# State-space scan and gated short convolution block with residual layer norm

A Trainium2 kernel in raw Bass, and a series of changes to it. Each change is traced through the code, then its result is given.

The kernel projects the tokens with fp32 weights split into a high and a low part: SP loads each weight half, the Scalar engine makes `w_hi`, the Vector engine makes `w_lo`, and TensorE accumulates in two parities of `acc`. Two hardware loops of four blocks interleave these halves with the state-space work, four state pairs to a block. For each pair the Scalar engine evacuates `bu`, Vector and Pool rotate it into a frame, Vector scans it, the result is rotated back into `hst`, and TensorE contracts it in `c_part` while Scalar keeps the final states. Vector also runs the short convolution, the GELU apart from its sigmoid, and the gating products, and a layer norm ends the kernel. Counting semaphores such as `h_ready`, `h_used`, `h_kept`, `half_done` and `dve_step` order the five queues and also consecutive instructions of one engine.

## The inputs

The reference program's inputs, by name, type and shape:

~~~text
x_prompt: float32 [1, 512, 2048]
x_sample: float32 [8, 8, 2048]
state_ssm_re: float32 [1, 8, 64, 64]
state_ssm_im: float32 [1, 8, 64, 64]
state_conv: float32 [1, 8, 2, 1024]
w_in: float32 [1, 2048, 10240]
ssm_a_re: float32 [1, 64, 64]
ssm_a_im: float32 [1, 64, 64]
ssm_log_dt: float32 [1, 64]
ssm_b_re: float32 [1, 64, 64, 16]
ssm_b_im: float32 [1, 64, 64, 16]
ssm_c_re: float32 [1, 64, 16, 64]
ssm_c_im: float32 [1, 64, 16, 64]
ssm_d: float32 [1, 1024]
w_glu: float32 [1, 1024, 1024]
w_out_a: float32 [1, 1024, 2048]
conv_w: float32 [1, 3, 1024]
w_out_c: float32 [1, 1024, 2048]
w_o: float32 [1, 2048, 2048]
ln_g: float32 [1, 2048]
ln_b: float32 [1, 2048]
~~~

## The kernel

This version passes the check below. Parts that the changes do not touch are left out, as marked.

~~~python
import numpy as np
import concourse.bass as bass
import concourse.mybir as mybir
from concourse.alu_op_type import AluOpType as ALU
F32 = mybir.dt.float32
F32R = mybir.dt.float32r
I32 = mybir.dt.int32
ACT = mybir.ActivationFunctionType
P = 128
D_MODEL = 2048
D_SSM = 1024
D_CONV = 1024
SEQ = 512
DEC_B = 8
DEC_T = 8
TOK = SEQ + DEC_B * DEC_T
TH = TOK // 2
KH = 8
KX = D_MODEL // P
NB = D_SSM // P
PAIRS = 32
STATE = 64
GC = 16
FINE = 16
COARSE = SEQ // FINE
SCAN_ENDS = 1 + DEC_B
ALPHA = float(2.0 ** 0.25)
LN_EPS = 1e-5
GELU_C = 0.044715
GELU_S = 2.0 * float(np.sqrt(2.0 / np.pi))
ROT_P = 2 * FINE + 2 * COARSE
C0 = 4 * 2 * 32
H0 = 4 * 2 * DEC_B
HOST_W = C0 + H0 + 1
CONV_W = 3 + 2 * DEC_B
QPAD = SEQ + 2 + DEC_B * (DEC_T + 2)
SETUP = PAIRS + NB * STATE
H_U = 0
H_CONV = H_U + 2 * NB
H_OUTC = H_CONV + 8 * NB
H_GLU = H_OUTC + 3 * KX
H_OUTA = H_GLU + 3 * NB
H_O = H_OUTA + 3 * KX
HALVES = H_O + 2 * KX
S_CONV = NB
S_OUTC = S_CONV + 4 * NB
S_GLU = S_OUTC + 2 * KX
S_OUTA = S_GLU + 2 * NB
S_O = S_OUTA + 2 * KX
POOL_BLOCKS = list(range(2, KX - 1, 3))
DVE_BLOCKS = [n for n in range(KX) if n not in POOL_BLOCKS]
MAGIC = 12582912.0
LOG2E = 1.4426950408889634
LN2_HI = 0.693359375
LN2_LO = -2.12194440e-4
TWO_PI = 2.0 * np.pi
PI_A = 6.28125
PI_B = float(np.float32(np.round((TWO_PI - PI_A) * 2.0 ** 20) / 2.0 ** 20))
PI_C = float(TWO_PI - PI_A - PI_B)
PI_LESS = 3.1415925
U_STORES = 16 * 3
B_STORES = 16 * 2 * 2
CONV_BU, CONV_C = (2, 5, 8, 11), (9, 15)
OUTC_BU, OUTC_C = (1, 3, 5, 7), (8, 11)
CONV_KEEP = (5, 8, 11, 14)
OUTC_KEEP = (4, 6, 8, 10)
class Steps:
    def __init__(self, sem, start=0):
        self.sem, self.base, self.k = sem, start, 0
    def at(self, base):
        self.base, self.k = base, 0
    def mark(self, ins):
        ins.then_inc(self.sem, 1)
        self.k += 1
    def value(self):
        return self.base + self.k
def build(nc, d):
    sb = lambda name, shape, dt=F32: nc.alloc_sbuf_tensor(name, shape, dt)
    sem = nc.alloc_semaphore
    xh = sb("xh", [P, KX, TOK], F32R)
    xl = sb("xl", [P, KX, TOK], F32R)
    w_raw = sb("w_raw", [P, 4, KH * P])
    w_hi = [sb(f"w_hi{i}", [P, KH * P], F32R) for i in range(2)]
    w_lo = [sb(f"w_lo{i}", [P, KH * P], F32R) for i in range(2)]
    conv_par = sb("conv_par", [P, NB, CONV_W])
    mask2 = sb("mask2", [P, 2])
    scan_mask = sb("scan_mask", [P, TOK])
    ones = sb("ones", [P, P])
    ln_par = sb("ln_par", [P, KX, 2])
    last_state = sb("last_state", [P, PAIRS, 2, SCAN_ENDS])
    last_conv = sb("last_conv", [P, NB, SCAN_ENDS, 2])
    base = nc.sbuf_base + (-nc.sbuf_base) % 32
    end = nc.sbuf_usable_end
    class Region:
        def __init__(self, at):
            self.at = at
        def __call__(self, name, shape, dt=F32):
            t = nc.alloc_sbuf_tensor_at(name, shape, dt, offset=self.at)
            self.at += -(-4 * int(np.prod(shape[1:])) // 32) * 32
            assert self.at <= end, (name, self.at, end)
            return t
    c0 = base
    c = Region(c0)
    gated_h = c("gated_h", [P, NB, TOK], F32R)
    gated_l = c("gated_l", [P, NB, TOK], F32R)
    d0 = c.at
# ... lines 107 to 173 left out
    acc = nc.alloc_psum_tensor("acc", [P, 2, 2, 512], F32)
    bu_ps = nc.alloc_psum_tensor("bu_ps", [P, 2, 512], F32)
    y_ps = nc.alloc_psum_tensor("y_ps", [P, 2, 512], F32)
    def halves_of(ps):
        return ps[:, :, 0:TH]
    def two(ap):
        return ap.rearrange("p (t n) -> p t n", t=2)
    u_dram = nc.dram_tensor("u_dram", [NB, P, TOK], F32, kind="Internal").ap()
    u_parts = nc.dram_tensor("u_parts", [NB, 4, 2, 32, TOK], F32, kind="Internal").ap()
    b_parts = nc.dram_tensor("b_parts", [2, NB, P, 2 * P], F32, kind="Internal").ap()
    y_dram = nc.dram_tensor("y_dram", [NB, P, TOK], F32, kind="Internal").ap()
    part_dram = nc.dram_tensor("part_dram", [KX, P, TOK], F32, kind="Internal").ap()
    rot = rot_all[:, :].rearrange("p (b j w) -> p b j w", j=4, w=ROT_P)
    def fine(c, a, b):
        return rot[:, :, :, c * FINE + a:c * FINE + b]
    def coarse(c, a, b):
        return rot[:, :, :, 2 * FINE + c * COARSE + a:2 * FINE + c * COARSE + b]
# ... lines 191 to 269 left out
    def load_half(sp, h, slot, first=False):
        src = d["w"][h]
        if not first:
            v = sp.snap(h - 3) if not isinstance(h, int) else h - 3
            sp.wait_ge(lo_ready, v)
        sp.dma_start(w_raw[:, slot, :], src).then_inc(raw_loaded[slot], 16)
# ... lines 276 to 278 left out
    def _(sp):
# ... lines 280 to 290 left out
        sp.dma_start(conv_par[:, :, :], d["conv_par"]).then_inc(const_loaded, 16)
        sp.dma_start(mask2[:, :], d["mask2"]).then_inc(const_loaded, 16)
        sp.dma_start(scan_mask[:, :], d["scan_mask"]).then_inc(const_loaded, 16)
        sp.dma_start(ln_par[:, :, :], d["ln_par"]).then_inc(const_loaded, 16)
        def phase_u(i, last):
            for l in range(4):
                load_half(sp, i * 4 + (H_U + l + 4), l)
                if l >= 2:
# ... lines 299 to 301 left out
                    sp.wait_ge(u_evac, v)
                    sp.dma_start(dst, u_stage[s][:, :]).then_inc(u_stored[s], 16)
                    parts = [u_parts[i * 2 + s, :, part] for part in range(2)]
                    sp.wait_ge(u_hi_ready, v)
                    sp.dma_start(parts[0], u_hi[s][:, :].bitcast(F32)).then_inc(u_stored[s], 16)
                    sp.wait_ge(u_lo_ready, v)
                    sp.dma_start(parts[1], u_lo[s][:, :].bitcast(F32)).then_inc(u_stored[s], 16)
        with sp.Fori(0, NB // 2 - 1) as i:
            phase_u(i, False)
        def load_block(b):
            a = (d["host_blk"][b], u_dram[b])
            v = sp.snap(b + 1) if not isinstance(b, int) else b + 1
            sp.wait_ge(y_read, v)
            for dst, src in zip((host_blk[:, :], u_blk[:, :]), a):
                sp.dma_start(dst, src).then_inc(blk_loaded, 16)
        def store_y(b):
            dst = y_dram[b]
            v = sp.snap(b + 1) if not isinstance(b, int) else b + 1
            sp.wait_ge(y_made, v)
            sp.dma_start(dst, y_pre[:, :]).then_inc(y_stored, 16)
        def load_pair(b, j):
# ... lines 323 to 330 left out
            for dst, src in zip(to, a):
                sp.dma_start(dst.bitcast(F32), src).then_inc(pair_loaded[j % 2], 16)
        sp.wait_ge(u_stored[0], U_STORES)
        load_block(0)
        phase_u(NB // 2 - 1, True)
        sp.wait_ge(const_loaded, 64)
        for part, (src, ready) in enumerate(((bb_hi, bb_hi_ready), (bb_lo, bb_lo_ready))):
            sp.wait_ge(ready, 2)
            sp.dma_start(b_parts[part, 0], src[:, 0].rearrange("p c g n -> p (c g n)").bitcast(F32))\
              .then_inc(b_stored, 16)
        sp.wait_ge(b_stored, 16 * 2)
        load_pair(0, 0)
        load_pair(0, 1)
        for part, src in enumerate((bb_hi, bb_lo)):
            sp.dma_start(b_parts[part, 1:].rearrange("b p n -> p b n"),
                         src[:, 1:].rearrange("p b c g n -> p b (c g n)").bitcast(F32)).then_inc(b_stored, 16)
        for s in range(2):
            sp.wait_ge(u_stored[s], U_STORES * NB // 2)
        with sp.Fori(0, 4) as i:
            for l in range(16):
                load_half(sp, i * 16 + (H_CONV + l + 4), l % 4)
                if l - 1 in CONV_BU:
                    j = CONV_BU.index(l - 1) + 2
                    if j == 4:
                        sp.wait_ge(b_stored, B_STORES)
                    load_pair(i + j // 4, j % 4)
            load_block(i + 1)
# ... lines 358 to 419 left out
        phase_o(KX // 2 - 1, True)
        sp.wait_ge(h_kept, 2 + PAIRS)
        sp.dma_start(d["out_state"], last_state[:, :, :, :]).then_inc(small_stored, 16)
        sp.wait_ge(conv_last, 2 * NB + 2)
# ... lines 424 to 431 left out
    def _(pe):
# ... lines 433 to 448 left out
        def fresh(par, n):
            if isinstance(n, int) and n == 0:
                return
            pe.wait_ge(acc_free[par], n)
        def x_there(k):
            pe.wait_ge(xl_ready, k + 1)
        def phase_u(i, head):
            for l in range(4):
                if l < 2 and not head:
                    fresh(l, i)
                half(i * 4 + (H_U + l), l, l % 2, xh, xl, (l // 2) * KH, l < 2, l >= 2,
                     per_block=x_there if head and l % 2 == 0 else None)
# ... lines 461 to 472 left out
        def c_part(p, b, j):
            if j == 0:
                pe.wait_ge(c_ready, b + 1)
                pe.wait_ge(y_read, b + 1)
            pe.wait_ge(h_ready, p * 2 + 7)
            for t in range(2):
                for c in range(2):
                    for jj in (j, j + 1):
# ... lines 481 to 483 left out
                        if t == 1 and c == 1:
                            ins.then_inc(h_used, 1)
        with pe.Fori(0, 4) as b:
            for l in range(16):
# ... lines 488 to 545 left out
        def merged_there(k):
            pe.wait_ge(xl_ready, KX + k + 1)
        def sum_features(ps, src):
            for t in range(2):
                ins = pe.matmul(ps[:, t, 0:TH], ones[:, :], src[:, t * TH:(t + 1) * TH], start=True, stop=True)
            return ins
        def sum_pivot():
            pe.wait_ge(ones_ready, 1)
            pe.wait_ge(r_ready, 1)
            sum_features(bu_ps, r_all[:, 0, :]).then_inc(pivot_sum, 1)
# ... lines 556 to 570 left out
    def _(act):
        act.sem_inc(bu_evac, 1)
        act.sem_inc(h_kept, 2)
        def split(h, slot, n, first=False):
            if first:
                act.wait_ge(raw_loaded[slot], 16)
            else:
                act.wait_ge(raw_loaded[slot], n * 16)
            if not (isinstance(h, int) and h < 2):
                act.wait_ge(half_done, h - 1)
            act.activation(w_hi[slot % 2][:, :], w_raw[:, slot, :], ACT.Copy).then_inc(hi_ready, 1)
        def split_next(i, per, h0, l):
            n = h0 + l + 1
            split(i * per + n, n % 4, i * (per // 4) + (n // 4 + 1))
        def evac_sig(dst, h, par, ready, free=True):
            act.wait_ge(half_done, h + 1)
            ins = act.activation(two(dst), halves_of(acc[:, par]), ACT.Sigmoid)
            ins.then_inc(ready, 1)
        def x_high(k):
            act.wait_ge(x_loaded[k if k < 4 else 3 + k // 4], 16)
            act.activation(xh[:, k, :], x_raw[:, k, :], ACT.Copy).then_inc(xh_ready, 1)
        x_high(0)
        split(0, 0, 1, True)
        for k in range(1, KH):
            x_high(k)
        def phase_u(i, head, sines=False, b_high=False):
            for l in range(4):
                split_next(i, 4, H_U, l)
                if head and l < 2:
                    for k in range(4):
                        x_high(KH + 4 * l + k)
                if sines and l == 1:
                    act.wait_ge(sin_in, 1)
                    act.activation(s_s[:, :], s_x[:, :], ACT.Sin).then_inc(sin_out, 1)
                    act.activation(s_c[:, :], s_x[:, :], ACT.Sin, scale=0.5).then_inc(sin_out, 1)
                if b_high and l == 1:
                    act.wait_ge(const_loaded, 64)
                    act.wait_ge(bb_ready, 2)
                    for g in range(2):
                        act.activation(bb_hi[:, :, :, g, :], bb[:, :, :, :], ACT.Copy,
                                       scale=mask2[:, g:g + 1]).then_inc(bb_hi_ready, 1)
                if l >= 2:
                    s = l - 2
                    act.wait_ge(half_done, i * 4 + (l + 1))
                    if head:
                        act.wait_ge(xl_ready, KX)
                    else:
                        act.wait_ge(u_stored[s], i * U_STORES)
                    act.activation(two(u_stage[s][:, :]), halves_of(acc[:, s]), ACT.Copy)\
                       .then_inc(u_evac, 1)
                    act.wait_ge(u_evac, i * 2 + (s + 1))
                    act.sem_inc(acc_free[s], 1)
                    act.activation(u_hi[s][:, :], u_stage[s][:, :], ACT.Copy).then_inc(u_hi_ready, 1)
        phase_u(0, True)
        phase_u(1, False, True)
        phase_u(2, False)
        phase_u(3, False, b_high=True)
        def decay(p, j, b):
            act.wait_ge(table_free, p + 1)
            act.activation(rmask[j % 2][:, :], scan_mask[:, :], ACT.Copy,
                           scale=mag_blk[:, j:j + 1]).then_inc(rmask_ready, 1)
        def evac_bu(p, j, c):
            act.wait_ge(bu_done, p * 2 + (c + 1))
            if c == 0:
                act.wait_ge(h_ready, p * 2 + 1)
            act.activation(two(bu[j % 2][:, c, :]), halves_of(bu_ps), ACT.Copy).then_inc(bu_evac, 1)
        def keep_states(p, j):
            act.wait_ge(h_ready, p * 2 + 5)
            act.activation(last_state[:, p, :, 0:1], hst[j % 2][:, :, SEQ - 1:SEQ], ACT.Copy)
            act.activation(last_state[:, p, :, 1:], hst[j % 2][:, :, SEQ + DEC_T - 1:TOK:DEC_T], ACT.Copy)\
               .then_inc(h_kept, 1)
        def keep_conv(cb):
            act.wait_ge(q_read, cb + 2)
            act.activation(last_conv[:, cb, 0, :], q_pad[:, SEQ:SEQ + 2], ACT.Copy).then_inc(conv_last, 1)
            qs = q_pad[:, SEQ + 2:QPAD].rearrange("p (b t) -> p b t", b=DEC_B)
            act.activation(last_conv[:, cb, 1:, :], qs[:, :, DEC_T:], ACT.Copy).then_inc(conv_last, 1)
        def conv_high(b, q):
            if q == 0:
                for s in range(2):
                    act.wait_ge(u_stored[s], U_STORES * NB // 2)
                act.wait_ge(b_stored, B_STORES)
            act.wait_ge(yc_ready, b * 2 + (q + 1))
            act.activation(gated_h[:, b * 2 + q, :], conv_t[:, :], ACT.Copy).then_inc(gh_ready, 1)
        def gelu_act(b):
            act.wait_ge(y_arg, b + 1)
            act.activation(y_tmp[:, :], y_tmp[:, :], ACT.Sigmoid, scale=GELU_S).then_inc(y_sig, 1)
        with act.Fori(0, 4) as b:
            for l in range(16):
                split_next(b, 16, H_CONV, l)
                if l + 1 in CONV_BU:
                    j = CONV_BU.index(l + 1)
                    if j == 0:
                        act.wait_ge(mag_ready, b + 1)
                    decay(b * 4 + j, j, b)
                if l in CONV_BU:
                    j = CONV_BU.index(l)
                    for c_ in range(2):
                        evac_bu(b * 4 + j, j, c_)
                        if l == 8 and c_ == 0:
                            conv_high(b, 0)
                if l in CONV_KEEP:
                    j = CONV_KEEP.index(l)
                    keep_states(b * 4 + j, j)
                if l % 8 == 1:
                    act.wait_ge(half_done, b * 16 + (H_CONV + l + 1))
                    act.wait_ge(q_read, b * 2 + (l // 8 + 1))
                    act.activation(two(conv_c[:, :]), halves_of(acc[:, 0]), ACT.Copy).then_inc(cc_ready, 1)
                    act.wait_ge(cc_ready, b * 2 + (l // 8 + 1))
                    act.sem_inc(acc_free[0], 1)
                if l % 8 == 5:
                    keep_conv(b * 2 + l // 8)
                if l == 15:
                    gelu_act(b)
                if l % 8 == 7:
                    q = l // 8
                    act.wait_ge(half_done, b * 16 + (H_CONV + l + 1))
                    act.activation(two(gate_t[:, :]), halves_of(acc[:, 1]), ACT.Sigmoid).then_inc(z_sig, 1)
                    if q == 1:
                        conv_high(b, 1)
        with act.Fori(0, 4) as i:
            for l in range(12):
                m = l // 3
                split_next(i, 12, H_OUTC, l)
                if l + 1 in OUTC_BU:
                    j = OUTC_BU.index(l + 1)
                    if j == 0:
                        act.wait_ge(mag_ready, i + 5)
                    decay(i * 4 + (16 + j), j, i)
                if l in OUTC_BU:
                    j = OUTC_BU.index(l)
                    for c_ in range(2):
                        evac_bu(i * 4 + (16 + j), j, c_)
                if l in OUTC_KEEP:
                    j = OUTC_KEEP.index(l)
                    keep_states(i * 4 + (16 + j), j)
                if l % 3 == 1:
                    act.wait_ge(half_done, i * 12 + (H_OUTC + l + 1))
                    act.wait_ge(part_made, i * 4 + m) if m else act.wait_ge(gl_ready, NB)
                    if m == 0:
                        act.wait_ge(acc_free[1], i * 4 + S_OUTC // 2)
                    act.activation(two(gate_t[:, :]), halves_of(acc[:, 0]), ACT.Sigmoid).then_inc(g_sig, 1)
                    act.wait_ge(g_sig, i * 4 + (m + 1))
                    act.sem_inc(acc_free[0], 1)
                if l == 11:
                    gelu_act(i + 4)
        for i in range(2):
            for l in range(12):
                split_next(i, 12, H_GLU, l)
                if i == 0 and l < NB:
                    act.wait_ge(y_loaded[l % 2], 16 * (l // 2 + 1))
                    act.activation(yh[:, l, :], y_in[l % 2][:, :], ACT.Copy).then_inc(yh_ready, 1)
                if l < 8 and l % 2:
                    n = l // 2
                    act.wait_ge(half_done, i * 12 + (H_GLU + l + 1))
                    if i:
                        act.wait_ge(gl_ready, NB + n + 1)
                    act.activation(two(silu_z[n][:, :]), halves_of(acc[:, n % 2]), ACT.Sigmoid)\
                       .then_inc(za_sig, 1)
                if l >= 8:
                    n = l - 8
                    act.wait_ge(half_done, i * 12 + (H_GLU + l + 1))
                    act.activation(two(sig_a[:, :]), halves_of(acc[:, n % 2]), ACT.Sigmoid)\
                       .then_inc(glu_sig, 1)
                    act.wait_ge(glu_sig, i * 4 + (n + 1))
                    act.sem_inc(acc_free[n % 2], 1)
                    act.wait_ge(ya_ready, i * 4 + (n + 1))
                    act.activation(gated_h[:, i * 4 + n, :], y_f[:, :], ACT.Copy).then_inc(gh_ready, 1)
        act.wait_ge(gl_ready, 2 * NB)
        def merged_high(k):
            act.wait_ge(merged_ready, k + 1)
            act.activation(xh[:, k, :], merged[:, k, :], ACT.Copy).then_inc(xh_ready, 1)
        def phase_outa(i, last):
            for l in range(12):
                m = l // 3
                split_next(i, 12, H_OUTA, l)
                if l % 3 == 1:
# ... lines 747 to 749 left out
                    else:
                        act.wait_ge(acc_free[1], i * 4 + S_OUTA // 2)
                    act.activation(two(sig_m[:, :]), halves_of(acc[:, 0]), ACT.Sigmoid).then_inc(ga_sig, 1)
                    act.wait_ge(ga_sig, i * 4 + (m + 1))
                    act.sem_inc(acc_free[0], 1)
# ... lines 755 to 761 left out
        def square(n, s):
            act.wait_ge(d_ready, n + 1)
            act.activation(sq[s][:, :], r_all[:, n, :], ACT.Square).then_inc(sq_ready, 1)
# ... lines 765 to 782 left out
        act.wait_ge(sums_done, 1)
        act.activation(two(mean[:, :]), halves_of(bu_ps), ACT.Copy, scale=1.0 / D_MODEL).then_inc(mean_ready, 1)
        act.wait_ge(var_ready, 1)
        act.activation(rstd[:, :], rstd[:, :], ACT.Sqrt).then_inc(std_ready, 1)
# ... lines 787 to 796 left out
    def _(dve):
        own = Steps(dve_step)
        def link(ins):
            own.mark(ins)
            dve.wait_ge(dve_step, own.value())
        def mark(ins):
            own.mark(ins)
        def split(h, slot):
            dve.wait_ge(hi_ready, h + 1)
            dve.tensor_tensor(w_lo[slot % 2][:, :], w_raw[:, slot, :], w_hi[slot % 2][:, :].bitcast(F32),
                              ALU.subtract).then_inc(lo_ready, 1)
        def split_next(i, per, h0, l):
            n = h0 + l + 1
            split(i * per + n, n % 4)
# ... lines 811 to 817 left out
        def x_low(k):
            dve.wait_ge(xh_ready, k + 1)
            dve.tensor_tensor(xl[:, k, :], x_raw[:, k, :], xh[:, k, :].bitcast(F32), ALU.subtract)\
               .then_inc(xl_ready, 1)
# ... lines 822 to 825 left out
        A_RE, A_IM = a_par[:, 0, :], a_par[:, 1, :]
        def exp_reduce(x, n):
            link(dve.tensor_scalar(s_k[:, 0:n], x, LOG2E, None, ALU.mult))
            link(dve.tensor_scalar(s_k[:, 0:n], s_k[:, 0:n], MAGIC, None, ALU.add))
            link(dve.tensor_scalar(s_k[:, 0:n], s_k[:, 0:n], MAGIC, None, ALU.subtract))
            link(dve.scalar_tensor_tensor(s_f[:, 0:n], s_k[:, 0:n], -LN2_HI, x, ALU.mult, ALU.add))
            link(dve.scalar_tensor_tensor(s_f[:, 0:n], s_k[:, 0:n], -LN2_LO, s_f[:, 0:n], ALU.mult, ALU.add))
        def exp_series(n):
            link(dve.tensor_scalar(s_p[:, 0:n], s_f[:, 0:n], 1.0 / 5040, None, ALU.mult))
            for m in (720, 120, 24, 6, 2, 1):
                link(dve.scalar_tensor_tensor(s_p[:, 0:n], s_p[:, 0:n], 1.0 / m, s_f[:, 0:n], ALU.add, ALU.mult))
# ... lines 837 to 842 left out
        def spread_dt():
            link(dve.tensor_copy(s_dt[:, 0:PAIRS], log_dt[:, 0:PAIRS]))
            link(dve.tensor_copy(s_dt[:, PAIRS:].rearrange("p (b s) -> p b s", b=NB),
                                 log_dt[:, PAIRS:].unsqueeze(2).to_broadcast([P, NB, STATE])))
# ... lines 847 to 879 left out
        def zoh_abs():
            link(dve.reciprocal(s_f[:, ch], s_f[:, ch]))
        def zoh_q(q, x, y, op):
            link(dve.tensor_tensor(q, x, a_re, ALU.mult))
            link(dve.tensor_tensor(s_p[:, ch], y, a_im, ALU.mult))
            link(dve.tensor_tensor(q, q, s_p[:, ch], op))
            link(dve.tensor_tensor(q, q, s_f[:, ch], ALU.mult))
# ... lines 887 to 900 left out
        for h in range(2 * NB):
            split(h + 1, (h + 1) % 4)
            if h >= 2 and h % 4 >= 2:
                s, n = h % 2, h // 4 * 2 + h % 2
                dve.wait_ge(u_hi_ready, n + 1)
                if n >= 2:
                    dve.wait_ge(u_stored[s], U_STORES * (n // 2))
                dve.tensor_tensor(u_lo[s][:, :], u_stage[s][:, :], u_hi[s][:, :].bitcast(F32), ALU.subtract)\
                   .then_inc(u_lo_ready, 1)
# ... lines 910 to 945 left out
        def spread(t, n):
            return t.unsqueeze(1).to_broadcast([P, 2, n])
        def to_frame(p, j):
            dve.wait_ge(table_ready, p * 2 + 2)
            dve.wait_ge(bu_evac, p * 2 + 3)
            dve.wait_ge(h_ready, p * 2 + 3)
            s = j % 2
            dve.tensor_tensor(m1[:, :, :], bu[s][:, :, :], spread(table[s][:, 0, :], TOK), ALU.mult)\
               .then_inc(prod1_ready, 1)
            dve.tensor_tensor(m2[:, :, :], bu[s][:, :, :], spread(table[s][:, 1, :], TOK), ALU.mult)\
               .then_inc(prod1_ready, 1)
        def scans(p, j):
            s = j % 2
            first = bu[s][:, :, SEQ:TOK:DEC_T]
            h0 = host_blk[:, C0 + j * 2 * DEC_B:C0 + (j + 1) * 2 * DEC_B].rearrange("p (c b) -> p c b", c=2)
            dve.wait_ge(v_ready, p * 2 + 2)
            link(dve.scalar_tensor_tensor(first, h0, mag_blk[:, j:j + 1], first,
                                          ALU.mult, ALU.add))
            dve.wait_ge(rmask_ready, p + 1)
            for c in range(2):
                ins = dve.tensor_tensor_scan(m1[:, c, :], rmask[s][:, :], bu[s][:, c, :], 0.0,
                                             ALU.mult, ALU.add)
                mark(ins)
            dve.wait_ge(dve_step, own.value())
            dve.tensor_tensor(bu[s][:, :, :], m1[:, :, :], spread(table[s][:, 0, :], TOK), ALU.mult)\
               .then_inc(prod2_ready, 1)
            ins = dve.tensor_tensor(m2[:, :, :], m1[:, :, :], spread(table[s][:, 1, :], TOK), ALU.mult)
            ins.then_inc(prod2_ready, 1)
            dve.wait_ge(prod2_ready, p * 2 + 2)
            dve.sem_inc(table_free, 1)
        def new_block(b, loaded):
            dve.wait_ge(blk_loaded, loaded)
            dve.tensor_copy(mag_blk[:, :], mag_all[:, bass.ds(b * 4, 4)]).then_inc(mag_ready, 1)
        def negate_c():
            v = host_blk[:, 0:C0].rearrange("p (j c n) -> p j c n", j=4, c=2)[:, :, 1, :]
            return dve.tensor_scalar(v, v, -1.0, None, ALU.mult)
        def read_y(b):
            dve.wait_ge(h_used, b * 4 + 6)
            dve.wait_ge(y_stored, b * 16 + 16)
            own.mark(dve.scalar_tensor_tensor(two(y_pre[:, :]), two(u_blk[:, :]),
                                              host_blk[:, C0 + H0:C0 + H0 + 1], halves_of(y_ps),
                                              ALU.mult, ALU.add))
            dve.wait_ge(dve_step, own.value())
            dve.sem_inc(y_read, 1)
        def gelu(b):
            link(dve.scalar_tensor_tensor(y_tmp[:, :], y_pre[:, :], GELU_C, y_pre[:, :], ALU.mult, ALU.mult))
            dve.scalar_tensor_tensor(y_tmp[:, :], y_tmp[:, :], 1.0, y_pre[:, :], ALU.add, ALU.mult)\
               .then_inc(y_arg, 1)
            dve.wait_ge(y_sig, b + 1)
            dve.tensor_tensor(y_pre[:, :], y_pre[:, :], y_tmp[:, :], ALU.mult).then_inc(y_made, 1)
        def free(par):
            dve.sem_inc(acc_free[par], 1)
        def conv_h(b, q, h):
            dve.wait_ge(conv_last, b * 4 + 2 * q + 2)
            cb = b * 2 + q
            link(dve.tensor_copy(cw[:, :], conv_par[:, cb, 0:3]))
            link(dve.tensor_copy(q_sample[:, :, 0:2],
                                 conv_par[:, cb, 3:3 + 2 * DEC_B].rearrange("p (s t) -> p s t", t=2)))
            dve.wait_ge(cc_ready, b * 2 + (q + 1))
            dve.wait_ge(half_done, h + 1)
            own.mark(dve.tensor_tensor(q_prompt[:, 2:2 + TH], conv_c[:, 0:TH], acc[:, 1, 0, 0:TH], ALU.mult))
            own.mark(dve.tensor_tensor(q_prompt[:, 2 + TH:2 + SEQ], conv_c[:, TH:SEQ],
                                       acc[:, 1, 1, 0:SEQ - TH], ALU.mult))
            own.mark(dve.tensor_tensor(q_sample[:, :, 2:], conv_c[:, SEQ:].rearrange("p (s t) -> p s t", s=DEC_B),
                                       acc[:, 1, 1, SEQ - TH:TH].rearrange("p (s t) -> p s t", s=DEC_B),
                                       ALU.mult))
            dve.wait_ge(dve_step, own.value())
            dve.sem_inc(q_read, 1)
            free(1)
        def conv_taps():
            c_s = conv_t[:, SEQ:].rearrange("p (s t) -> p s t", s=DEC_B)
            for k in range(3):
                pr, sa = q_prompt[:, k:k + SEQ], q_sample[:, :, k:k + DEC_T]
                w = cw[:, k:k + 1]
                if k == 0:
                    own.mark(dve.tensor_scalar(conv_t[:, 0:SEQ], pr, w, None, ALU.mult))
                    link(dve.tensor_scalar(c_s, sa, w, None, ALU.mult))
                else:
                    own.mark(dve.scalar_tensor_tensor(conv_t[:, 0:SEQ], pr, w, conv_t[:, 0:SEQ],
                                                      ALU.mult, ALU.add))
                    link(dve.scalar_tensor_tensor(c_s, sa, w, c_s, ALU.mult, ALU.add))
        def conv_b(h):
            dve.wait_ge(half_done, h + 1)
            link(dve.tensor_tensor(two(conv_t[:, :]), two(conv_t[:, :]), halves_of(acc[:, 0]), ALU.mult))
            free(0)
        def conv_z(b, q, h):
            dve.wait_ge(half_done, h + 1)
            dve.wait_ge(z_sig, b * 2 + (q + 1))
            link(dve.tensor_tensor(two(gate_t[:, :]), two(gate_t[:, :]), halves_of(acc[:, 1]), ALU.mult))
            free(1)
            dve.tensor_tensor(conv_t[:, :], conv_t[:, :], gate_t[:, :], ALU.mult).then_inc(yc_ready, 1)
        def conv_low(b, q):
            dve.wait_ge(gh_ready, b * 2 + (q + 1))
            hi = gated_h[:, b * 2 + q, :]
            lo = gated_l[:, b * 2 + q, :]
            dve.tensor_tensor(lo, conv_t[:, :], hi.bitcast(F32), ALU.subtract).then_inc(gl_ready, 1)
        STEPS_CONV = own.value()
        count = {}
        def conv_body(b):
            for l in range(16):
                split_next(b, 16, H_CONV, l)
                if l == 1:
                    new_block(b, b * 32 + 32)
                    link(dve.memset(q_pad[:, 0:2], 0.0))
                    negate_c().then_inc(c_ready, 1)
                if l - 1 in CONV_BU:
                    j = CONV_BU.index(l - 1)
                    scans(b * 4 + j, j)
                if l == 8:
                    conv_low(b, 0)
                if l in CONV_BU:
                    j = CONV_BU.index(l)
                    to_frame(b * 4 + j, j)
                h = b * 16 + (H_CONV + l)
                if l == 15:
                    read_y(b)
                    gelu(b)
                if l % 8 == 3:
                    conv_h(b, l // 8, h)
                if l % 8 == 4:
                    conv_taps()
                if l % 8 == 5:
                    conv_b(h)
                if l % 8 == 7:
                    conv_z(b, l // 8, h)
                if l == 15:
                    conv_low(b, 1)
        CONV_STEPS = 41
        with dve.Fori(0, 4) as b:
            own.at(b * CONV_STEPS + STEPS_CONV)
            conv_body(b)
            assert own.k == CONV_STEPS, own.k
        STEPS_OUTC = STEPS_CONV + 4 * CONV_STEPS
        OUTC_STEPS = 14
        with dve.Fori(0, 4) as i:
            own.at(i * OUTC_STEPS + STEPS_OUTC)
            for l in range(12):
                m = l // 3
                split_next(i, 12, H_OUTC, l)
                if l == 0:
                    new_block(i + 4, i * 32 + 32 * 5)
                    negate_c().then_inc(c_ready, 1)
                if l - 1 in OUTC_BU:
                    j = OUTC_BU.index(l - 1)
                    scans(i * 4 + (16 + j), j)
                if l in OUTC_BU:
                    j = OUTC_BU.index(l)
                    to_frame(i * 4 + (16 + j), j)
                if l == 11:
                    read_y(i + 4)
                    gelu(i + 4)
                if l % 3 == 2:
                    dve.wait_ge(half_done, i * 12 + (H_OUTC + l + 1))
                    dve.wait_ge(g_sig, i * 4 + (m + 1))
                    dve.wait_ge(part_stored[m % 2], i * 32 + 16 * (m // 2 + 1))
                    dve.tensor_tensor(two(part_st[m % 2][:, :]), two(gate_t[:, :]), halves_of(acc[:, 1]),
                                      ALU.mult).then_inc(part_made, 1)
                    dve.wait_ge(part_made, i * 4 + (m + 1))
                    free(1)
            assert own.k == OUTC_STEPS, own.k
        own.at(STEPS_OUTC + 4 * OUTC_STEPS)
        STEPS_GLU = own.value()
        for i in range(2):
            for l in range(12):
                split_next(i, 12, H_GLU, l)
                if i == 0 and l < NB:
                    dve.wait_ge(yh_ready, l + 1)
                    dve.tensor_tensor(yl[:, l, :], y_in[l % 2][:, :], yh[:, l, :].bitcast(F32), ALU.subtract)\
                       .then_inc(yl_ready, 1)
                if l < 8 and l % 2:
# ... lines 1116 to 1120 left out
                if l >= 8:
# ... lines 1122 to 1130 left out
                    dve.tensor_tensor(y_f[:, :], y_f[:, :], sig_a[:, :], ALU.mult).then_inc(ya_ready, 1)
                    dve.wait_ge(gh_ready, i * 4 + (NB + n + 1))
                    hi = gated_h[:, i * 4 + n, :].bitcast(F32)
                    dve.tensor_tensor(gated_l[:, i * 4 + n, :], y_f[:, :], hi, ALU.subtract).then_inc(gl_ready, 1)
        STEPS_OUTA = own.value()
        def merged_low(k):
            dve.wait_ge(xh_ready, KX + k + 1)
            dve.tensor_tensor(xl[:, k, :], merged[:, k, :], xh[:, k, :].bitcast(F32), ALU.subtract)\
               .then_inc(xl_ready, 1)
# ... lines 1140 to 1160 left out
        STEPS_O = STEPS_OUTA + KX
        own.at(STEPS_O)
        def take_r(i, s):
# ... lines 1164 to 1166 left out
            dve.scalar_tensor_tensor(two(r_all[:, n, :]), two(x_in[s][:, :]), ALPHA, halves_of(acc[:, s]),
                                     ALU.mult, ALU.add).then_inc(r_ready, 1)
            dve.wait_ge(r_ready, n + 1)
            free(s)
        def take_d(i, s, first=False):
            n = i * 2 + s
            out = r_all[:, n, :]
            dve.tensor_tensor(out, out, pivot[:, :], ALU.subtract).then_inc(d_ready, 1)
            dve.wait_ge(d_ready, n + 1)
            if first:
# ... lines 1177 to 1210 left out
        link(dve.tensor_tensor(mean_r[:, :], mean[:, :], mean[:, :], ALU.mult))
        dve.tensor_tensor(rstd[:, :], rstd[:, :], mean_r[:, :], ALU.subtract).then_inc(var_ready, 1)
        dve.wait_ge(std_ready, 1)
        link(dve.reciprocal(rstd[:, :], rstd[:, :]))
        dve.tensor_tensor(mean_r[:, :], mean[:, :], rstd[:, :], ALU.mult).then_inc(rstd_ready, 1)
        dve.wait_ge(rstd_ready, 1)
        for n in DVE_BLOCKS:
            link(dve.tensor_tensor(r_all[:, n, :], r_all[:, n, :], rstd[:, :], ALU.mult))
            dve.tensor_tensor(r_all[:, n, :], r_all[:, n, :], mean_r[:, :], ALU.subtract).then_inc(norm_dve, 1)
    @blk.gpsimd
    def _(pool):
        pool.sem_inc(h_ready, 3)
        pool.sem_inc(h_used, 2)
        def make_table(p, s):
            pool.wait_ge(table_free, p + 1)
            at = p * ROT_P
            f = lambda c: rot_all[:, bass.ds(at + c * FINE, FINE)].unsqueeze(1).to_broadcast([P, COARSE, FINE])
            g = lambda c: rot_all[:, bass.ds(at + (2 * FINE + c * COARSE), COARSE)]\
                .unsqueeze(2).to_broadcast([P, COARSE, FINE])
            grid = lambda x: x.rearrange("p (a b) -> p a b", b=FINE)
            for c, (ga, gb) in enumerate(((0, 1), (1, 0))):
                pool_step.mark(pool.tensor_tensor(grid(table[s][:, c, 0:SEQ]), g(ga), f(0), ALU.mult))
                pool_step.mark(pool.tensor_tensor(grid(t_tmp[:, c, :]), g(gb), f(1), ALU.mult))
                sample = rot_all[:, bass.ds(at + c * FINE, DEC_T)].unsqueeze(1).to_broadcast([P, DEC_B, DEC_T])
                pool_step.mark(pool.tensor_copy(
                    table[s][:, c, SEQ:].rearrange("p (b t) -> p b t", b=DEC_B), sample))
            pool.wait_ge(pool_step.sem, pool_step.value())
            for c, op in enumerate((ALU.subtract, ALU.add)):
                out = table[s][:, c, 0:SEQ]
                pool.tensor_tensor(out, out, t_tmp[:, c, :], op).then_inc(table_ready, 1)
        pool_step = Steps(sem("pool_step"))
        def step(ins):
            pool_step.mark(ins)
            pool.wait_ge(pool_step.sem, pool_step.value())
        def tmp(t, n):
            return t[:, 0:PAIRS * n].rearrange("p (b j n) -> p b j n", j=4, n=n)
        def turn(out, a, by, n):
# ... lines 1248 to 1251 left out
            step(pool.tensor_tensor(tmp(s_k, n), a[1], e(by[0]), ALU.mult))
            step(pool.tensor_tensor(out[0], tmp(turn_t[0], n), tmp(turn_t[1], n), ALU.subtract))
            step(pool.tensor_tensor(out[1], tmp(s_x, n), tmp(s_k, n), ALU.add))
        def fine_table(n):
            turn([fine(c, n, 2 * n) for c in (0, 1)], [fine(c, 0, n) for c in (0, 1)],
                 [fine(c, n - 1, n) for c in (0, 1)], n)
        def coarse_start():
            step(pool.memset(coarse(0, 0, 1), 1.0))
            step(pool.memset(coarse(1, 0, 1), 0.0))
            for c in range(2):
                step(pool.tensor_copy(coarse(c, 1, 2), fine(c, FINE - 1, FINE)))
        def coarse_table(n):
            turn([coarse(c, n, n + 1) for c in (0, 1)], [coarse(c, n - 1, n) for c in (0, 1)],
                 [coarse(c, 1, 2) for c in (0, 1)], 1)
            turn([coarse(c, n + 1, 2 * n) for c in (0, 1)], [coarse(c, 1, n) for c in (0, 1)],
                 [coarse(c, n, n + 1) for c in (0, 1)], n - 1)
        def add_frame(p, j):
            s = j % 2
            pool.wait_ge(prod1_ready, p * 2 + 2)
            pool.tensor_tensor(bu[s][:, 0, :], m1[:, 0, :], m2[:, 1, :], ALU.add).then_inc(v_ready, 1)
            pool.tensor_tensor(bu[s][:, 1, :], m1[:, 1, :], m2[:, 0, :], ALU.subtract).then_inc(v_ready, 1)
        def add_back(p, j):
            s = j % 2
            pool.wait_ge(prod2_ready, p * 2 + 2)
            pool.wait_ge(h_used, p + 1)
            pool.wait_ge(h_kept, p + 1)
            pool.tensor_tensor(hst[s][:, 0, :], bu[s][:, 0, :], m2[:, 1, :], ALU.subtract).then_inc(h_ready, 1)
            pool.tensor_tensor(hst[s][:, 1, :], bu[s][:, 1, :], m2[:, 0, :], ALU.add).then_inc(h_ready, 1)
        def block(p0, k0, last):
            pool_step.at(k0)
            for j in range(4):
                add_frame(p0 + j, j)
                if j < 3:
                    make_table(p0 + (j + 1), (j + 1) % 2)
                add_back(p0 + j, j)
            if not last:
                make_table(p0 + 4, 0)
        pool.wait_ge(phase_ready, 1)
        for n in (1, 2, 4, 8):
            fine_table(n)
        coarse_start()
        for n in (2, 3):
            turn([coarse(c, n, n + 1) for c in (0, 1)], [coarse(c, n - 1, n) for c in (0, 1)],
                 [coarse(c, 1, 2) for c in (0, 1)], 1)
        for n in (4, 8, 16):
            coarse_table(n)
        make_table(0, 0)
        per = 6 * 4
        tables_start = pool_step.value()
        with pool.Fori(0, NB - 1) as b:
# ... lines 1302 to 1306 left out
        for n in POOL_BLOCKS:
            pool_step.mark(pool.tensor_tensor(r_all[:, n, :], r_all[:, n, :], rstd[:, :], ALU.mult))
            pool.wait_ge(pool_step.sem, pool_step.value())
            pool.tensor_tensor(r_all[:, n, :], r_all[:, n, :], mean_r[:, :], ALU.subtract).then_inc(norm_pool, 1)
    block.__exit__(None, None, None)
def kernel(x_prompt, x_sample, state_ssm_re, state_ssm_im, state_conv, w_in, ssm_a_re, ssm_a_im,
# ... lines 1313 to 1319 left out
    def halves(w):
        k, n = w.shape
        v = w.reshape(k // (KH * P), KH, P, n // P, P).transpose(3, 0, 2, 1, 4)
        return v.reshape(n // P, k // (KH * P), P, KH * P)
# ... lines 1324 to 1327 left out
    def side_by_side(v):
        return [v[n + o][k:k + 1] for n in range(0, len(v), 2) for k in range(2) for o in range(2)]
# ... lines 1330 to 1340 left out
    def two_layouts(a):
        states = a.reshape(PAIRS, 2 * STATE).T
        channels = np.broadcast_to(a.reshape(NB, 8, 1, STATE), (NB, 8, GC, STATE))
        channels = channels.transpose(1, 2, 0, 3).reshape(P, NB * STATE)
        return np.concatenate([states, channels], 1)
# ... lines 1346 to 1349 left out
    def channel_rows(a):
        return a.reshape(NB, 8, STATE, GC).transpose(1, 3, 0, 2).reshape(P, NB * STATE)
# ... lines 1352 to 1377 left out
    for name, a in arrays.items():
        a = np.ascontiguousarray(a)
        feed[f"in_{name}"] = a
        d[name] = nc.dram_tensor(f"in_{name}", a.shape, F32, kind="ExternalInput").ap()
    for name, shape in (("outT", [KX, P, TOK]), ("out_state", [P, PAIRS, 2, SCAN_ENDS]),
                        ("out_conv", [P, NB, SCAN_ENDS, 2])):
        d[name] = nc.dram_tensor(name, shape, F32, kind="ExternalOutput").ap()
# ... lines 1385 to 1395 left out
~~~

## The check

Each version is built for the chip and then run in the instruction-level simulator with its race detector on. The run must end, and the outputs must be finite and agree with the reference within bounds. A version can fail by a data race (a PSUM bank conflict among them), a semaphore race, a deadlock, NaN or inf, wrong values, a read of memory that it has not written, or a refusal by the build. The simulator fills memory that was never written with NaN and refuses most reads of bytes that still belong to an earlier tile.

## Change 1, to the kernel above

~~~diff
--- before.py
+++ after.py
@@ -60,9 +60,9 @@
 PI_LESS = 3.1415925
 U_STORES = 16 * 3
 B_STORES = 16 * 2 * 2
-CONV_BU, CONV_C = (2, 5, 8, 11), (9, 15)
-OUTC_BU, OUTC_C = (1, 3, 5, 7), (8, 11)
-CONV_KEEP = (5, 8, 11, 14)
+CONV_BU, CONV_C = (2, 5, 8, 11), (8, 14)
+OUTC_BU, OUTC_C = (2, 4, 6, 8), (7, 11)
+CONV_KEEP = (4, 7, 10, 13)
 OUTC_KEEP = (4, 6, 8, 10)
 class Steps:
     def __init__(self, sem, start=0):
@@ -679,7 +679,7 @@
                     act.sem_inc(acc_free[0], 1)
                 if l % 8 == 5:
                     keep_conv(b * 2 + l // 8)
-                if l == 15:
+                if l == CONV_C[1]:
                     gelu_act(b)
                 if l % 8 == 7:
                     q = l // 8
@@ -711,7 +711,7 @@
                     act.activation(two(gate_t[:, :]), halves_of(acc[:, 0]), ACT.Sigmoid).then_inc(g_sig, 1)
                     act.wait_ge(g_sig, i * 4 + (m + 1))
                     act.sem_inc(acc_free[0], 1)
-                if l == 11:
+                if l == OUTC_C[1]:
                     gelu_act(i + 4)
         for i in range(2):
             for l in range(12):
@@ -973,6 +973,10 @@
             ins.then_inc(prod2_ready, 1)
             dve.wait_ge(prod2_ready, p * 2 + 2)
             dve.sem_inc(table_free, 1)
+            dve.wait_ge(h_used, p + 1)
+            dve.wait_ge(h_kept, p + 1)
+            dve.tensor_tensor(hst[s][:, 0, :], bu[s][:, 0, :], m2[:, 1, :], ALU.subtract).then_inc(h_ready, 1)
+            dve.tensor_tensor(hst[s][:, 1, :], bu[s][:, 1, :], m2[:, 0, :], ALU.add).then_inc(h_ready, 1)
         def new_block(b, loaded):
             dve.wait_ge(blk_loaded, loaded)
             dve.tensor_copy(mag_blk[:, :], mag_all[:, bass.ds(b * 4, 4)]).then_inc(mag_ready, 1)
@@ -1057,7 +1061,7 @@
                     j = CONV_BU.index(l)
                     to_frame(b * 4 + j, j)
                 h = b * 16 + (H_CONV + l)
-                if l == 15:
+                if l == CONV_C[1]:
                     read_y(b)
                     gelu(b)
                 if l % 8 == 3:
@@ -1082,7 +1086,7 @@
             for l in range(12):
                 m = l // 3
                 split_next(i, 12, H_OUTC, l)
-                if l == 0:
+                if l == 1:
                     new_block(i + 4, i * 32 + 32 * 5)
                     negate_c().then_inc(c_ready, 1)
                 if l - 1 in OUTC_BU:
@@ -1091,7 +1095,7 @@
                 if l in OUTC_BU:
                     j = OUTC_BU.index(l)
                     to_frame(i * 4 + (16 + j), j)
-                if l == 11:
+                if l == OUTC_C[1]:
                     read_y(i + 4)
                     gelu(i + 4)
                 if l % 3 == 2:
@@ -1270,20 +1274,12 @@
             pool.wait_ge(prod1_ready, p * 2 + 2)
             pool.tensor_tensor(bu[s][:, 0, :], m1[:, 0, :], m2[:, 1, :], ALU.add).then_inc(v_ready, 1)
             pool.tensor_tensor(bu[s][:, 1, :], m1[:, 1, :], m2[:, 0, :], ALU.subtract).then_inc(v_ready, 1)
-        def add_back(p, j):
-            s = j % 2
-            pool.wait_ge(prod2_ready, p * 2 + 2)
-            pool.wait_ge(h_used, p + 1)
-            pool.wait_ge(h_kept, p + 1)
-            pool.tensor_tensor(hst[s][:, 0, :], bu[s][:, 0, :], m2[:, 1, :], ALU.subtract).then_inc(h_ready, 1)
-            pool.tensor_tensor(hst[s][:, 1, :], bu[s][:, 1, :], m2[:, 0, :], ALU.add).then_inc(h_ready, 1)
         def block(p0, k0, last):
             pool_step.at(k0)
             for j in range(4):
                 add_frame(p0 + j, j)
                 if j < 3:
                     make_table(p0 + (j + 1), (j + 1) % 2)
-                add_back(p0 + j, j)
             if not last:
                 make_table(p0 + 4, 0)
         pool.wait_ge(phase_ready, 1)
~~~

The change moves the `add_back` subtraction and addition from Pool into `scans` on the Vector engine and shifts several schedule positions of the pair, `c_part` and gelu work. Two things are to be checked: whether the new `h_used` and `h_kept` waits in `scans` are always met by work not queued behind them, and whether `new_block` at `l == 1` precedes every reader of `mag_blk` and `host_blk`.

`pool.sem_inc(h_used, 2)` and `act.sem_inc(h_kept, 2)` start both counters at 2, so `scans(p)`, waiting for p + 1, needs only pairs up to p-2. In the first loop scans stand at Vector steps 3, 6, 9, 12, keeps at Scalar steps 4, 7, 10, 13, and `c_part` at 8 and 14. `scans(2)` wants 3 of each: `keep_states(0)` gives `h_kept` 3, and the first `c_part`, released by `h_ready` 7 = 3 + 2 × 2 from `scans(1)` at step 6, gives `h_used` 4. The second loop has scans at 3, 5, 7, 9, keeps at 4, 6, 8, 10, `c_part` at 7 and 11, again two pairs back. `to_frame` still waits for `h_ready` 2p + 3, which holds its write of `m2` behind the moved reads.

In the second loop `decay` for j = 0 runs at Scalar step 1, but first waits for `mag_ready` i + 5, which `new_block(i + 4)` brings. The first scan is at step 3, with `to_frame` at step 2 and its `v_ready` chain in between. `c_part` waits for `c_ready`, and `read_y` stands at step 11. Every reader follows the copy. In the first loop `gelu` and `gelu_act` both move to step 14, where Scalar's split needs `half_done` through half 13, whose low part Vector makes at step 12.

Verdict: it passes the check.

Result: the version passed the check.

## Change 2, on top of change 1

~~~diff
--- before.py
+++ after.py
@@ -62,6 +62,7 @@
 B_STORES = 16 * 2 * 2
 CONV_BU, CONV_C = (2, 5, 8, 11), (8, 14)
 OUTC_BU, OUTC_C = (2, 4, 6, 8), (7, 11)
+CONV_TAPS = (4, 13)
 CONV_KEEP = (4, 7, 10, 13)
 OUTC_KEEP = (4, 6, 8, 10)
 class Steps:
@@ -86,6 +87,7 @@
     mask2 = sb("mask2", [P, 2])
     scan_mask = sb("scan_mask", [P, TOK])
     ones = sb("ones", [P, P])
+    sig_table = sb("sig_table", [P, 1])
     ln_par = sb("ln_par", [P, KX, 2])
     last_state = sb("last_state", [P, PAIRS, 2, SCAN_ENDS])
     last_conv = sb("last_conv", [P, NB, SCAN_ENDS, 2])
@@ -605,6 +607,7 @@
                     act.activation(s_c[:, :], s_x[:, :], ACT.Sin, scale=0.5).then_inc(sin_out, 1)
                 if b_high and l == 1:
                     act.wait_ge(const_loaded, 64)
+                    act.activation(sig_table[:, :], mask2[:, 0:1], ACT.Sigmoid)
                     act.wait_ge(bb_ready, 2)
                     for g in range(2):
                         act.activation(bb_hi[:, :, :, g, :], bb[:, :, :, :], ACT.Copy,
@@ -666,8 +669,8 @@
                     j = CONV_BU.index(l)
                     for c_ in range(2):
                         evac_bu(b * 4 + j, j, c_)
-                        if l == 8 and c_ == 0:
-                            conv_high(b, 0)
+                if l == 8:
+                    conv_high(b, 0)
                 if l in CONV_KEEP:
                     j = CONV_KEEP.index(l)
                     keep_states(b * 4 + j, j)
@@ -1066,7 +1069,7 @@
                     gelu(b)
                 if l % 8 == 3:
                     conv_h(b, l // 8, h)
-                if l % 8 == 4:
+                if l in CONV_TAPS:
                     conv_taps()
                 if l % 8 == 5:
                     conv_b(h)
@@ -1095,7 +1098,7 @@
                 if l in OUTC_BU:
                     j = OUTC_BU.index(l)
                     to_frame(i * 4 + (16 + j), j)
-                if l == OUTC_C[1]:
+                if l == 11:
                     read_y(i + 4)
                     gelu(i + 4)
                 if l % 3 == 2:
@@ -1274,12 +1277,20 @@
             pool.wait_ge(prod1_ready, p * 2 + 2)
             pool.tensor_tensor(bu[s][:, 0, :], m1[:, 0, :], m2[:, 1, :], ALU.add).then_inc(v_ready, 1)
             pool.tensor_tensor(bu[s][:, 1, :], m1[:, 1, :], m2[:, 0, :], ALU.subtract).then_inc(v_ready, 1)
+        def add_back(p, j):
+            s = j % 2
+            pool.wait_ge(prod2_ready, p * 2 + 2)
+            pool.wait_ge(h_used, p + 1)
+            pool.wait_ge(h_kept, p + 1)
+            pool.tensor_tensor(hst[s][:, 0, :], bu[s][:, 0, :], m2[:, 1, :], ALU.subtract).then_inc(h_ready, 1)
+            pool.tensor_tensor(hst[s][:, 1, :], bu[s][:, 1, :], m2[:, 0, :], ALU.add).then_inc(h_ready, 1)
         def block(p0, k0, last):
             pool_step.at(k0)
             for j in range(4):
                 add_frame(p0 + j, j)
                 if j < 3:
                     make_table(p0 + (j + 1), (j + 1) % 2)
+                add_back(p0 + j, j)
             if not last:
                 make_table(p0 + 4, 0)
         pool.wait_ge(phase_ready, 1)
~~~

The change adds `add_back` on Pool, an early Sigmoid into `sig_table`, a later second `conv_taps`, and `conv_high(b, 0)` after both `evac_bu` calls. Two things are to be checked: whether `conv_taps` at step 13 completes `conv_t` before `conv_b` uses it, and whether `h_ready` and the writes of `hst` keep one ordered pair of updates per scan.

In `conv_body`, `if l in CONV_TAPS:` stands above `if l % 8 == 5:`, so at step 13 `conv_taps` is issued before `conv_b`. Each tap ends in a `link`, whose wait on `own.value()` also covers the marked prompt part. All six steps have completed when `conv_b` multiplies `conv_t`. The earlier contents were read by Scalar before `gh_ready`, which `conv_low(b, 0)` awaited at step 8. This place holds.

`scans` already ends with a subtraction and an addition into `hst`, each raising `h_ready`; `add_back` on Pool now issues the same two. For pair 0 the waits on both sides are `prod2_ready` 2, `h_used` 1 and `h_kept` 1, and none of them counts the other engine's update. Vector's latest wait on Pool is `v_ready` 2, from `add_frame(0, 0)`. Pool's subtraction into `hst[0][:, 0, :]` comes eight `make_table` instructions later, so Vector's subtraction into the same bytes is unordered against it: a data race. The doubled count, 3 to 7 after one pair, would also release `c_part` early, but those increments come only from these clashing updates.

Verdict: it fails with a data race.

Result: the version failed with a data race.

~~~text
RaceCondition: Single-core race (core 0)
WRITE(h0_83) without proper synchronization with prior op WRITE(h0_83) which is Pool instruction #100, but this WRITE is only synchronized with Pool instructions through #91.
Prior Instruction I-7909 :  PL TensorTensor wait:S[h_kept]>=R[Pool_tmp_7868] out=[dt.float32@h0_83_set:[[1152, 128], [1, 576]]] in=[dt.float32@bu0_79_set:[[1152, 128], [1, 576]], dt.float32@m2_82_set+576:[[1152, 128], [1, 576]]] op=AluOpType.subtract  update:S[h_ready]++1
Current Instruction I-6531 : DVE TensorTensor wait:S[h_kept]>=R[DVE_tmp_6517] out=[dt.float32@h0_83_set:[[1152, 128], [1, 576]]] in=[dt.float32@bu0_79_set:[[1152, 128], [1, 576]], dt.float32@m2_82_set+576:[[1152, 128], [1, 576]]] op=AluOpType.subtract  update:S[h_ready]++1
~~~

## Change 3, on top of change 1

~~~diff
--- before.py
+++ after.py
@@ -62,6 +62,7 @@
 B_STORES = 16 * 2 * 2
 CONV_BU, CONV_C = (2, 5, 8, 11), (8, 14)
 OUTC_BU, OUTC_C = (2, 4, 6, 8), (7, 11)
+CONV_TAPS = (4, 13)
 CONV_KEEP = (4, 7, 10, 13)
 OUTC_KEEP = (4, 6, 8, 10)
 class Steps:
@@ -86,6 +87,7 @@
     mask2 = sb("mask2", [P, 2])
     scan_mask = sb("scan_mask", [P, TOK])
     ones = sb("ones", [P, P])
+    sig_table = sb("sig_table", [P, 1])
     ln_par = sb("ln_par", [P, KX, 2])
     last_state = sb("last_state", [P, PAIRS, 2, SCAN_ENDS])
     last_conv = sb("last_conv", [P, NB, SCAN_ENDS, 2])
@@ -605,6 +607,7 @@
                     act.activation(s_c[:, :], s_x[:, :], ACT.Sin, scale=0.5).then_inc(sin_out, 1)
                 if b_high and l == 1:
                     act.wait_ge(const_loaded, 64)
+                    act.activation(sig_table[:, :], mask2[:, 0:1], ACT.Sigmoid)
                     act.wait_ge(bb_ready, 2)
                     for g in range(2):
                         act.activation(bb_hi[:, :, :, g, :], bb[:, :, :, :], ACT.Copy,
@@ -666,8 +669,6 @@
                     j = CONV_BU.index(l)
                     for c_ in range(2):
                         evac_bu(b * 4 + j, j, c_)
-                        if l == 8 and c_ == 0:
-                            conv_high(b, 0)
                 if l in CONV_KEEP:
                     j = CONV_KEEP.index(l)
                     keep_states(b * 4 + j, j)
@@ -679,14 +680,18 @@
                     act.sem_inc(acc_free[0], 1)
                 if l % 8 == 5:
                     keep_conv(b * 2 + l // 8)
-                if l == CONV_C[1]:
+                if l == 15:
                     gelu_act(b)
                 if l % 8 == 7:
                     q = l // 8
                     act.wait_ge(half_done, b * 16 + (H_CONV + l + 1))
                     act.activation(two(gate_t[:, :]), halves_of(acc[:, 1]), ACT.Sigmoid).then_inc(z_sig, 1)
-                    if q == 1:
-                        conv_high(b, 1)
+                    if q == 0:
+                        for s in range(2):
+                            act.wait_ge(u_stored[s], U_STORES * NB // 2)
+                        act.wait_ge(b_stored, B_STORES)
+                    act.wait_ge(yc_ready, b * 2 + (q + 1))
+                    act.activation(gated_h[:, b * 2 + q, :], conv_t[:, :], ACT.Copy).then_inc(gh_ready, 1)
         with act.Fori(0, 4) as i:
             for l in range(12):
                 m = l // 3
@@ -1066,7 +1071,7 @@
                     gelu(b)
                 if l % 8 == 3:
                     conv_h(b, l // 8, h)
-                if l % 8 == 4:
+                if l in CONV_TAPS:
                     conv_taps()
                 if l % 8 == 5:
                     conv_b(h)
~~~

The change puts both `gated_h` copies right after the gate Sigmoid, moves the Scalar engine's `gelu_act` to step 15 and the second `conv_taps` to step 13, and adds a `sig_table` activation. Two things are to be checked: whether the Scalar engine can reach `gelu_act` while `gelu` waits on `y_sig` at step 14, and whether `yc_ready` can arrive while it waits at step 7.

`gelu(b)` at Vector step 14 raises `y_arg` and then stops at `dve.wait_ge(y_sig, b + 1)`. Before `gelu_act(b)` at step 15, Scalar's `split_next` needs the block's half 16 loaded and `half_done` through half 14. SP's load of half 16 waits on the low part of half 12, made at Vector step 11. Half 14's low part is made at step 13, and its `acc[:, 1]` was freed by `conv_h` at step 11. Scalar's step 13 needs `scans` of step 12 and `q_read` of step 11. All of this precedes the stall, and `gelu_act` stands above step 15's gate Sigmoid, so `y_sig` arrives.

At step 7 Scalar issues the Sigmoid with `z_sig` before it waits for `yc_ready` 2b + 1. `conv_z` at Vector step 7 needs that `z_sig`, half 7, and the `hi_ready` of the split that opened Scalar's step, so it can run. SP itself awaited `u_stored` 192 before its loop, and the four `b_stored` transfers are issued there too. One copy per q raises `gh_ready` to 2b + 1 and 2b + 2, as `conv_low` counts, and `conv_taps` at 13 comes after the first `conv_low` and above `conv_b`.

Verdict: it passes the check.

Result: the version passed the check.

## Change 4, on top of change 1

~~~diff
--- before.py
+++ after.py
@@ -62,6 +62,7 @@
 B_STORES = 16 * 2 * 2
 CONV_BU, CONV_C = (2, 5, 8, 11), (8, 14)
 OUTC_BU, OUTC_C = (2, 4, 6, 8), (7, 11)
+CONV_TAPS = (4, 13)
 CONV_KEEP = (4, 7, 10, 13)
 OUTC_KEEP = (4, 6, 8, 10)
 class Steps:
@@ -86,6 +87,7 @@
     mask2 = sb("mask2", [P, 2])
     scan_mask = sb("scan_mask", [P, TOK])
     ones = sb("ones", [P, P])
+    sig_table = sb("sig_table", [P, 1])
     ln_par = sb("ln_par", [P, KX, 2])
     last_state = sb("last_state", [P, PAIRS, 2, SCAN_ENDS])
     last_conv = sb("last_conv", [P, NB, SCAN_ENDS, 2])
@@ -605,6 +607,7 @@
                     act.activation(s_c[:, :], s_x[:, :], ACT.Sin, scale=0.5).then_inc(sin_out, 1)
                 if b_high and l == 1:
                     act.wait_ge(const_loaded, 64)
+                    act.activation(sig_table[:, :], mask2[:, 0:1], ACT.Sigmoid)
                     act.wait_ge(bb_ready, 2)
                     for g in range(2):
                         act.activation(bb_hi[:, :, :, g, :], bb[:, :, :, :], ACT.Copy,
@@ -666,8 +669,8 @@
                     j = CONV_BU.index(l)
                     for c_ in range(2):
                         evac_bu(b * 4 + j, j, c_)
-                        if l == 8 and c_ == 0:
-                            conv_high(b, 0)
+                if l == 8:
+                    conv_high(b, 0)
                 if l in CONV_KEEP:
                     j = CONV_KEEP.index(l)
                     keep_states(b * 4 + j, j)
@@ -1066,7 +1069,7 @@
                     gelu(b)
                 if l % 8 == 3:
                     conv_h(b, l // 8, h)
-                if l % 8 == 4:
+                if l in CONV_TAPS:
                     conv_taps()
                 if l % 8 == 5:
                     conv_b(h)
~~~

The change runs `conv_high(b, 0)` after both `evac_bu` calls of step 8, moves the second `conv_taps` to step 13, and adds a Sigmoid into the new `sig_table`. Two things are to be checked: whether both `bu_done` counts can arrive while `conv_low` waits on `gh_ready`, and whether `conv_t` and `q_pad` stay ordered among `conv_taps`, `keep_conv` and `conv_b` at step 13.

At step 8 Scalar runs `evac_bu` twice for pair p = 4b + 2 and then `conv_high(b, 0)`, while Vector, past `split_next`, waits in `conv_low(b, 0)` for `gh_ready` 2b + 1. The evacuations want `bu_done` 2p + 1 and 2p + 2 from TensorE, and `h_ready` 2p + 1 = 8b + 5, reached with pair 4b at Vector step 3. The Vector increments that TensorE's work up to here uses are older than the stall: `acc_free` from `conv_h` at 3 and `conv_b` at 5, low parts through half 8, `c_ready` b + 1 from step 1, `y_read` b + 1, which `load_block(b)` already awaited, and `h_ready` 8b + 7 for `c_part` from the scan at 6. `bu_evac` is Scalar's own, and `yc_ready` came at step 7. Vector awaits these evacuations in `to_frame`, behind `conv_low`, so no circle forms.

At step 13 `conv_taps` stands above `conv_b`, and its last `link` waits for all six tap steps before `conv_t` is multiplied. Scalar's read of the old `conv_t` ended before `gh_ready`, awaited at step 8. `keep_conv` only reads `q_pad`, after `q_read` from step 11, and the next `conv_h` waits for `conv_last`. `sig_table` is filled from `mask2` behind `const_loaded` 64.

Verdict: it passes the check.

Result: the version passed the check.
